# A change to a kernel

A Trainium2 kernel in raw Bass. Each change is traced through the code before it is run; then its result is given, and at the end why.

## The inputs

From the reference program:

~~~python
D_MODEL = 1024
BATCH = 1
SEQ = 512
DEPTH = 1
HG_HEADS = 4
HG_KDIM = 128
HG_VDIM = 128
HG_WIDTH = HG_HEADS * HG_VDIM
HG_FDIM = HG_HEADS * HG_KDIM
HG_CHUNK = 64
ATT_HEADS = 4
ATT_HEAD_DIM = 128
ATT_WIDTH = ATT_HEADS * ATT_HEAD_DIM
IDX_HEADS = 8
IDX_DIM = 64
INDEX_TOPK_MAX = 256
QUERY_BLOCK = 128
D_MIX = HG_WIDTH + ATT_WIDTH
ROPE_THETA = 500000.0
ROPE_FRACTION = 4
D_FF = -(-8 * D_MODEL // (3 * 256)) * 256
N_MOD = 6
EPS = 1e-6
IN_SIZES = (HG_FDIM, HG_FDIM, HG_WIDTH, HG_WIDTH,
            ATT_WIDTH, ATT_WIDTH, ATT_WIDTH,
            IDX_HEADS * IDX_DIM, IDX_DIM, IDX_HEADS)
D_IN = sum(IN_SIZES)
kernel_name = "hymba_hgrn2_dsa_block"
_drawn_inputs = setup_inputs
def setup_inputs(seed: int = 0) -> dict:
    key = jax.random.key(seed)
    ks = jax.random.split(key, 20)
    nrm = lambda k, shape, s: jax.random.normal(k, shape, jnp.float32) * s
    gain = lambda k, shape: 1.0 + 0.02 * jax.random.normal(k, shape, jnp.float32)
    x = nrm(ks[0], (BATCH, SEQ, D_MODEL), 1.0)
    c = nrm(ks[1], (BATCH, D_MODEL), 1.0)
    positions = (jnp.arange(SEQ, dtype=jnp.int32)[None, :]
                 + jax.random.randint(ks[2], (BATCH, 1), 0, 4096, dtype=jnp.int32))
    return {
        "x": x,
        "c": c,
        "positions": positions,
        "w_ada": nrm(ks[3], (DEPTH, D_MODEL, N_MOD * D_MODEL), 0.5 * D_MODEL ** -0.5),
        "b_ada": nrm(ks[4], (DEPTH, N_MOD * D_MODEL), 0.01),
        "norm_pre_mix": gain(ks[5], (DEPTH, D_MODEL)),
        "norm_post_mix": gain(ks[6], (DEPTH, D_MODEL)),
        "norm_pre_ffn": gain(ks[7], (DEPTH, D_MODEL)),
        "norm_post_ffn": gain(ks[8], (DEPTH, D_MODEL)),
        "w_in": nrm(ks[9], (DEPTH, D_MODEL, D_IN), D_MODEL ** -0.5),
        "hgrn_lower_bound": nrm(ks[10], (DEPTH + 1, HG_FDIM), 1.0),
        "hgrn_out_norm": gain(ks[11], (DEPTH, HG_WIDTH)),
        "idx_k_norm_w": gain(ks[12], (DEPTH, IDX_DIM)),
        "idx_k_norm_b": nrm(ks[13], (DEPTH, IDX_DIM), 0.02),
        "w_out": nrm(ks[14], (DEPTH, D_MIX, D_MODEL), D_MIX ** -0.5),
        "w_ffn_in": nrm(ks[15], (DEPTH, D_MODEL, 2 * D_FF), D_MODEL ** -0.5),
        "w_ffn_out": nrm(ks[16], (DEPTH, D_FF, D_MODEL), D_FF ** -0.5),
    }
def setup_inputs(seed=0):
    import zlib
    import numpy as np
    out = dict(_drawn_inputs(seed))
    spreads = {}
    factors = {'b_ada': 3.092,
     'norm_pre_mix': 4.832,
     'norm_post_mix': 8.0,
     'norm_pre_ffn': 22.583,
     'norm_post_ffn': 35.699,
     'hgrn_out_norm': 8.0,
     'idx_k_norm_w': 8.0,
     'idx_k_norm_b': 8.0}
    for name, (base, spread) in spreads.items():
        noise = np.random.default_rng([zlib.crc32(name.encode()), seed]).standard_normal(out[name].shape)
        drawn = base * np.exp(spread * noise) if base else spread * noise
        out[name] = __import__('jax').numpy.asarray(drawn.astype(out[name].dtype))
    for name, factor in factors.items():
        out[name] = (out[name] * factor).astype(out[name].dtype)
    return out
~~~

## The kernel

This version passes the check below. Parts that the changes do not touch are left out, as marked.

~~~python
from contextlib import ExitStack
import numpy as np
import concourse.bass as bass
from concourse import mybir
P = 128
D_MODEL = 1024
SEQ = 512
HG_HEADS = 4
ATT_HEADS = 4
HEAD = 128
IDX_HEADS = 8
IDX_DIM = 64
# ... lines 13 to 16 left out
KT = D_MODEL // P
TT = SEQ // P
FT = D_FF // P
COL_Q, COL_F, COL_I, COL_G = 0, 512, 1024, 1536
COL_AQ, COL_AK, COL_AV, COL_IQ, COL_IK = 2048, 2560, 3072, 3584, 4096
IK_COLS = IDX_DIM + IDX_HEADS
D_IN = COL_IK + IK_COLS
G_HG, G_ATT, G_OUT, G_FIN, G_FOUT = 8, 24, 36, 44, 88
N_GROUPS = G_FOUT + FT
U_HG, U_ATT, U_OUT, U_FIN, U_FOUT = (2, 2, 2, 2), (6, 6, 6), (10, 10, 10, 6), (12, 12, 12, 8), (23, 23, 23, 19)
# ... lines 27 to 36 left out
C_BADA, C_PRE_MIX, C_PRE_FFN, C_ONORM, C_LB = 0, 48, 56, 64, 68
N_PRM = 76
def build(nc, x, c, positions, w_ada, b_ada, norm_pre_mix, norm_post_mix, norm_pre_ffn, norm_post_ffn, w_in,
# ... lines 40 to 44 left out
    with ctx:
        def sb(name, cols, dt=f32, parts=P):
            return ctx.enter_context(nc.sbuf_tensor(name, [parts, cols], dt))
        def sem(name):
            return ctx.enter_context(nc.semaphore(name))
        h_hi, h_lo = sb("h_hi", KT * SEQ, f32r), sb("h_lo", KT * SEQ, f32r)
        w_raw = [sb(f"w_raw{s}", 1024) for s in range(4)]
        w_hi = [sb(f"w_hi{s}", 1024, f32r) for s in range(4)]
        w_lo = [sb(f"w_lo{s}", 1024, f32r) for s in range(4)]
        mix = sb("mix", KT * SEQ)
        act = sb("act", FT * SEQ)
        res = sb("res", 5376)
        score = sb("score", 1152)
        bias = sb("bias", 1280)
        rope = sb("rope", 2048)
        adaw = sb("adaw", 4 * ADA_COLS)
# ... lines 61 to 67 stand in the diff
        dup = sb("dup", P)
        swap_idx = sb("swap_idx", P)
        prm_rows = sb("prm_rows", P)
        c_rows = sb("c_rows", P, parts=KT)
        prm = sb("prm", N_PRM)
        rc = sb("rc", 4)
        knorm = sb("knorm", 2)
        mod = sb("mod", 48)
# ... lines 76 to 80 left out
        eps = sb("eps", 1)
        w_tok = sb("w_tok", IDX_HEADS * TT)
        ss, rstd = sb("ss", 16), sb("rstd", 8)
        top8 = sb("top8", 24)
        mx, nmx, rs, ri = sb("mx", TT), sb("nmx", TT), sb("rs", TT), sb("ri", TT)
        def part(t, at, n=SEQ):
            return t[:, at:at + n]
        f_, q_sig, q_raw, g_sig, g_raw, q_f, k_b, tot, i_t, i_tok, o_sq, o_rstd, o_n = (
            part(act, n * SEQ) for n in range(13))
        att_hg = act[:, 13 * SEQ:13 * SEQ + 2560]
        at_diag = att_hg.rearrange("p (c x) -> p c x", x=SEQ + P)[:, :, 0:P]
        xn = part(act, 0, TT * D_MODEL)
# ... lines 93 to 99 stand in the diff
        ang = [part(score, 0), part(score, SEQ), part(bias, P), part(bias, P + SEQ)]
        pos_i, pos, turn_fix = part(gate_ffn, 0), part(gate_ffn, SEQ), part(act, 10240)
        f_w, g_w = part(act, 9216), part(act, 9728)
        xr = part(res, 0, TT * D_MODEL)
        iq = part(res, 0, 2048)
        ik, ikw, r_tmp = part(res, 2048), part(res, 2560), part(res, 3072)
        r_tmp2 = part(res, 4608)
# ... lines 107 to 112 left out
        gate_mix = part(score, 0, 1024)
# ... lines 114 to 123 left out
        ps = [ctx.enter_context(nc.psum_tensor(f"ps{b}", [P, SEQ], f32)) for b in range(8)]
# ... lines 125 to 139 left out
        w_loaded = [sem(f"w_loaded{s}") for s in range(4)]
        hi_ok, lo_ok, group_done = sem("hi_ok"), sem("lo_ok"), sem("group_done")
        idx_done, idx_raw = sem("idx_done"), sem("idx_raw")
        ang_step, sin_ok = sem("ang_step"), sem("sin_ok")
        ss_ok, ln_ok, rstd_ok, xn_ok = sem("ss_ok"), sem("ln_ok"), sem("rstd_ok"), sem("xn_ok")
        xt_mm, h32_even, h32_odd, hhi_ok, hlo_ok = (sem(n) for n in (
# ... lines 146 to 157 left out
        lvl_ready, lvl_mm, lvl_out, tot_ok = sem("lvl_ready"), sem("lvl_mm"), sem("lvl_out"), sem("tot_ok")
        o_mm, osq_ok, oss_mm, oln_ok, ors_ok, on_ok, hg_out = (sem(n) for n in (
            "o_mm", "osq_ok", "oss_mm", "oln_ok", "ors_ok", "on_ok", "hg_out"))
# ... lines 161 to 167 stand in the diff
        h_free = sem("h_free")
        silu_done, act_ok = [sem(f"silu_done{v}") for v in range(2)], [sem(f"act_ok{v}") for v in range(2)]
        stored = sem("stored")
# ... lines 171 to 173 left out
        def _(sp):
# ... lines 175 to 178 left out
            for t in range(TT):
                sp.dma_start(xr[:, t * D_MODEL:(t + 1) * D_MODEL], x[0, t * P:(t + 1) * P, :]).then_inc(x_loaded[t], 16)
# ... lines 181 to 188 left out
            def load_idx(k):
                slot = k % 4
                sp.dma_start(w_raw[slot][:, 0:IDX_COLS],
                             w_in[0][k * P:(k + 1) * P, COL_IQ:COL_IQ + IDX_COLS]).then_inc(w_loaded[slot], 16)
            load_start_ada(0)
            load_start_ada(1)
            rows = [(C_BADA, b_ada, 48), (C_PRE_MIX, norm_pre_mix, 8), (C_PRE_FFN, norm_pre_ffn, 8),
# ... lines 196 to 211 left out
            sp.wait_ge(xt_mm, 2 * TT)
            load_start_ada(4)
            load_start_ada(5)
            for k in (4, 5):
                sp.wait_ge(lo_ok, k - 3)
# ... lines 217 to 265 left out
            sp.dma_start(sum_gate_mix[0:1, :], b_ada[0:1, 2 * D_MODEL:3 * D_MODEL]).then_inc(mix_bias, 16)
# ... lines 267 to 281 left out
            sp.dma_start(gate_mix, norm_post_mix.broadcast_to([P, D_MODEL])).then_inc(post_loaded, 16)
            sp.dma_start(gate_ffn[:, :], norm_post_ffn.broadcast_to([P, D_MODEL])).then_inc(post_loaded, 16)
# ... lines 284 to 298 left out
            for t in range(TT):
                sp.dma_start(xr[:, t * D_MODEL:(t + 1) * D_MODEL], x[0, t * P:(t + 1) * P, :]).then_inc(x_again, 16)
            sp.wait_ge(ffn_zero, 1)
            sp.dma_start(sum_gate_ffn[0:1, :], b_ada[0:1, 5 * D_MODEL:6 * D_MODEL]).then_inc(ffn_bias, 16)
            def load_fin(i):
                for u, (tile, half) in enumerate(((0, 0), (0, 1), (1, 0), (1, 1))):
                    wait_apart(lo_ok, i * 4 + (G_FIN - 3 + u))
# ... lines 306 to 311 left out
            with sp.Fori(0, FT // 4) as i:
                for u in range(4):
                    wait_apart(lo_ok, i * 4 + (G_FOUT - 3 + u))
                    load_rows(w_ffn_out, i * 4 + u, u)
# ... lines 316 to 325 stand in the diff
            def step(ins):
                steps[0] += 1
                ins.then_inc(const_step, 1)
                pool.wait_ge(const_step, steps[0])
            step(pool.memset(ones[:, :], 1.0))
            step(pool.memset(eps[:, :], EPS))
            step(pool.affine_select(out=ident[:, :], in_=ones[:, :], compare_op=ALU.is_equal, fill=0.0, base=0,
# ... lines 333 to 338 left out
            for lo in range(2):
                v = swap_idx[:, :].rearrange("p (b n) -> p b n", b=2)[:, :, 8 * lo:8 * lo + 8]
                step(pool.affine_select(out=v, in_=v, compare_op=ALU.not_equal, fill=1.0, base=0 if lo else -8,
                                        pattern=[[-IDX_DIM, 2], [-1, 8]], channel_multiplier=1))
            step(pool.memset(bias_t[0], 0.0))
            step(pool.affine_select(out=bias_t[0], in_=bias_t[0], compare_op=ALU.is_ge, fill=NEG, base=0,
                                    pattern=[[-1, P]], channel_multiplier=1))
# ... lines 346 to 352 stand in the diff
                step(pool.affine_select(out=m, in_=m, compare_op=ALU.is_ge, fill=0.0, base=0,
# ... lines 354 to 366 stand in the diff
            pool.wait_ge(ada_used, START_ADA)
            pool.wait_ge(sin_ok, 4)
# ... lines 369 to 372 left out
        def _(sc):
            def split_hi(slot, use, free, n=1024):
                sc.wait_ge(w_loaded[slot], use * 16 + 16)
# ... lines 376 to 381 stand in the diff
                          ACT.Silu).then_inc(silu_ok, 1)
            def row_stats(seen, t):
# ... lines 384 to 395 stand in the diff
                              bias=eps[:, :]).then_inc(ln_ok, 1)
# ... lines 397 to 413 stand in the diff
                sc.wait_ge(xt_mm, 2 * t + 1)
                sc.activation(xt.rearrange("p (k s) -> p k s", k=KT)[:, 0:4, t * P:(t + 1) * P],
                              ps[2 * (t % 3)][:, :].rearrange("p (k s) -> p k s", k=4), ACT.Copy).then_inc(xt_low, 1)
            row_stats(0, 0)
            row_stats(0, 1)
            row_stats(0, 2)
# ... lines 420 to 426 left out
            def copy_rows(pair):
# ... lines 428 to 430 left out
                sc.activation(ada_rows[:, :], ps[7][:, :], ACT.Copy).then_inc(start_rows, 1)
            def split_h(k):
                sc.wait_ge(h32_ok, k + 1)
                sc.activation(h_hi[:, k * SEQ:(k + 1) * SEQ], xt[:, k * SEQ:(k + 1) * SEQ],
                              ACT.Copy).then_inc(hhi_ok, 1)
# ... lines 436 to 453 left out
            for at, n in enumerate(IDX_ORDER):
                rows = IK_COLS if n == 4 else P
                if n == IDX_ORDER[-1]:
                    sc.wait_ge(group_done, G_HG)
                else:
                    sc.wait_ge(idx_done, at + 1)
                sc.activation(ikw[0:rows, :] if n == 4 else iq[:, n * SEQ:(n + 1) * SEQ], ps[n][0:rows, :],
                              ACT.Copy).then_inc(idx_raw, 1)
            split_hi(2, U_HG[2], G_HG - 1)
            sc.wait_ge(wt_mm, 1)
            sc.activation(w_tok[:, :], ps[4][:, 0:IDX_HEADS * TT], ACT.Copy,
                          scale=float(IDX_HEADS ** -0.5 * IDX_DIM ** -0.5)).then_inc(wt_ok, 1)
# ... lines 466 to 468 left out
            sc.activation(relu[1][0:IDX_DIM, :], ps[7][0:IDX_DIM, :], ACT.Ln, scale=1.0 / IDX_DIM,
                          bias=eps[0:IDX_DIM, :]).then_inc(ikln, 1)
# ... lines 471 to 495 left out
            def level_32(h):
# ... lines 497 to 502 left out
                for j in range(4):
                    rows = slice(32 * j, 32 * j + 32)
# ... lines 505 to 560 left out
            sc.activation(ik, ps[7][:, :], ACT.Copy).then_inc(ik_ok, 1)
# ... lines 562 to 573 left out
            def split_x_hi(k):
                tile_k = slice(k * SEQ, (k + 1) * SEQ)
                sc.activation(h_hi[:, tile_k], mix[:, tile_k], ACT.Copy).then_inc(xs_hi, 1)
            def att_body(h, last):
# ... lines 578 to 583 left out
                sc.activation(av_tok, ps[6][:, :], ACT.Copy).then_inc(v_ok, 1)
                def put_pt(t):
                    sc.wait_ge(pt_mm, h * 4 + (t + 1))
                    sc.activation(pt.rearrange("p (s t) -> p s t", s=TT)[:, 0:t + 1, t * P:(t + 1) * P],
                                  ps[4 + t % 2][:, 0:P * (t + 1)].rearrange("p (s t) -> p s t", s=t + 1),
                                  ACT.Copy).then_inc(pt_ok, 1)
                for t in range(TT):
                    sc.wait_ge(nm_ok, h * 4 + (t + 1))
                    sc.activation(probs[t], probs[t], ACT.Exp, bias=nmx[:, t:t + 1], scale=float(HEAD ** -0.5),
                                  accum_out=rs[:, t:t + 1]).then_inc(exp_ok, 1)
# ... lines 594 to 607 left out
            att_body(ATT_HEADS - 1, True)
            for k in range(4, KT):
# ... lines 610 to 631 stand in the diff
                sc.wait_ge(yln_ok, n + 1)
                sc.activation(rstd[:, 4 + t:5 + t], rstd[:, 4 + t:5 + t], ACT.Exp, scale=-0.5).then_inc(yrs_ok, 1)
# ... lines 634 to 645 stand in the diff
            with sc.Fori(0, FT // 2) as i:
                for u in range(4):
                    if u < 2:
                        split_hi(u + 2, i + U_FIN[u + 2], i * 4 + (G_FIN + u - 1))
                    else:
                        split_hi(u - 2, i + (U_FIN[u - 2] + 1), i * 4 + (G_FIN + u - 1))
                    if u % 2 == 0:
                        sc.wait_ge(group_done, i * 4 + (G_FIN + u + 1))
                        sc.activation(silu_g[u // 2], ps[u][:, :], ACT.Silu).then_inc(silu_done[u // 2], 1)
            nc.scalar.preload_act_table_set("natural_log_exp_and_others")
            with sc.Fori(0, FT // 4) as i:
# ... lines 657 to 663 stand in the diff
            def wait_apart(s, value):
                ve.wait_ge(s, value)
                ve.sem_inc(ve_waits, 1)
# ... lines 667 to 672 stand in the diff
                part_k = slice(k * SEQ, (k + 1) * SEQ)
                V.tensor_tensor(h_lo[:, part_k], mix[:, part_k], h_hi[:, part_k].bitcast(f32),
                                ALU.subtract).then_inc(xs_ok, 1)
# ... lines 676 to 678 left out
            c3 = float(np.float32(two_pi - c1 - c2))
            steps = [0]
            def astep(ins):
# ... lines 682 to 687 stand in the diff
                                rstd[:, t:t + 1], None, ALU.mult).then_inc(xn_ok, 1)
            def angles(kind, second_half):
                a, turns = ang[2 * kind + 1], ang[2 * kind]
# ... lines 691 to 704 left out
            def add_sum(h, n):
# ... lines 706 to 716 left out
                else:
                    V.scalar_tensor_tensor(out=total, in0=w, scalar=silu, in1=total, op0=ALU.mult,
                                           op1=ALU.add).then_inc(sum_used, 1)
            def add_tail(k):
                ve.wait_ge(tail_loaded, k * 16 + 16)
                V.tensor_copy(silu_k[:, :], silu_pad[:, ds(k * 32, 1)]).then_inc(tail_k, 1)
                ve.wait_ge(tail_k, k + 1)
                ve.wait_ge(sum_used, k + SUMS)
                V.scalar_tensor_tensor(out=sum_gate_ffn, in0=tail_slot, scalar=silu_k[:, :], in1=sum_gate_ffn,
# ... lines 726 to 747 stand in the diff
                              ps[2 * (t % 3) + 1][:, :].rearrange("p (k s) -> p k s", k=4)).then_inc(xt_high, 1)
            norm_rows(0, 0)
            norm_rows(0, 1)
            copy_xt_high(0)
            norm_rows(0, 2)
# ... lines 753 to 759 left out
            V.tensor_tensor(lb_diff[:, :], prm[:, C_LB:C_LB + 4], prm[:, C_LB + 4:C_LB + 8],
                            ALU.subtract).then_inc(lbd_ok, 1)
# ... lines 762 to 766 left out
            def start_mods(pair):
                ve.wait_ge(start_cols, pair + 1)
                two = slice(2 * pair, 2 * pair + 2)
                V.tensor_tensor(mod[:, 0:16].rearrange("p (a j) -> p a j", a=2)[:, :, two],
                                ps[6][:, 0:4].rearrange("p (a j) -> p a j", a=2),
                                prm[:, 0:16].rearrange("p (a j) -> p a j", a=2)[:, :, two],
                                ALU.add).then_inc(start_mod, 1)
# ... lines 774 to 778 left out
            def feature_in(k):
                xk = xt[:, k * SEQ:(k + 1) * SEQ]
                V.tensor_scalar(xk, xk, scale_mix[:, k:k + 1], mod[:, k:k + 1], ALU.mult, ALU.add).then_inc(h32_ok, 1)
            def feature_lo(k):
                ve.wait_ge(hhi_ok, k + 1)
                V.tensor_tensor(h_lo[:, k * SEQ:(k + 1) * SEQ], xt[:, k * SEQ:(k + 1) * SEQ],
                                h_hi[:, k * SEQ:(k + 1) * SEQ].bitcast(f32), ALU.subtract).then_inc(hlo_ok, 1)
# ... lines 786 to 872 left out
            def hg_body(h):
# ... lines 874 to 894 left out
                for st in range(LEVELS):
# ... lines 896 to 936 left out
                    elif st in (0, 2, 5, 9):
                        at, slot = {0: (5, 1), 2: (6, 2), 5: (7, 3), 9: (8, 0)}[st]
# ... lines 939 to 955 left out
            def att_body(h, first, last):
# ... lines 957 to 973 left out
                for t in range(TT):
                    wait_apart(lg_mm, h * 4 + (t + 1))
                    V.tensor_tensor_reduce(out=probs[t], in0=ps[2 + t % 2][:, 0:P * (t + 1)], in1=bias_t[t], scale=1.0,
                                           scalar=TAKEN, op0=ALU.add, op1=ALU.max,
                                           accum_out=mx[:, t:t + 1]).then_inc(lg_ok, 1)
# ... lines 979 to 1000 left out
                if last:
                    ve.wait_ge(post_loaded, 32)
                    for b in range(2):
                        ve.wait_ge(gate_mm, b + 1)
                        V.tensor_tensor(gate_mix[:, b * SEQ:(b + 1) * SEQ], ps[2 + b][:, :],
                                        gate_mix[:, b * SEQ:(b + 1) * SEQ], ALU.mult).then_inc(gate_ok, 1)
                    ve.wait_ge(ada_sum, 1)
                    V.tensor_tensor(mod[:, 24:40], ps[6][:, 0:16], prm[:, 24:40], ALU.add).then_inc(mod_ok, 1)
# ... lines 1009 to 1013 left out
            att_body(ATT_HEADS - 1, False, True)
            ve.wait_ge(mod_ok, 1)
# ... lines 1016 to 1034 stand in the diff
                split_lo(G_OUT + k, k % 4)
# ... lines 1036 to 1049 stand in the diff
                ve.wait_ge(group_done, i * 4 + (G_FIN + 2 * v + 2))
                V.tensor_tensor(act[:, ds(i * 2 * SEQ + v * SEQ, SEQ)], silu_g[v], ps[2 * v + 1][:, :],
                                ALU.mult).then_inc(act_ok[v], 1)
# ... lines 1053 to 1063 left out
            def split_act(k, slot):
                at = slice(slot * SEQ, (slot + 1) * SEQ)
                if isinstance(k, int) and k < 4:
                    ve.wait_ge(h_free, k + 1)
                else:
                    ve.wait_ge(group_done, k + (G_FOUT - 3))
                V.tensor_copy(h_hi[:, at], act[:, ds(k * SEQ, SEQ)]).then_inc(xs_hi, 1)
                ve.wait_ge(xs_hi, k + (KT + 1))
                V.tensor_tensor(h_lo[:, at], act[:, ds(k * SEQ, SEQ)], h_hi[:, at].bitcast(f32),
                                ALU.subtract).then_inc(xs_ok, 1)
# ... lines 1074 to 1076 left out
            for b in range(2):
                ve.wait_ge(gate_mm, b + 3)
                V.tensor_tensor(gate_ffn[:, b * SEQ:(b + 1) * SEQ], ps[4 + b][:, :],
                                gate_ffn[:, b * SEQ:(b + 1) * SEQ], ALU.mult).then_inc(gate_ok, 1)
# ... lines 1081 to 1092 left out
            with ve.Fori(1, FT // 4) as i:
                for u in range(4):
                    split_act(i * 4 + u, u)
                    split_lo(i * 4 + (G_FOUT + u), u)
            for k in range(FT // 4 * 4, FT):
                split_act(k, k % 4)
# ... lines 1099 to 1105 stand in the diff
            def feature_step(k, slot, bank, rows=P, freeing=False):
                wh = w_hi[slot][:, k * rows:(k + 1) * rows]
                wl = w_lo[slot][:, k * rows:(k + 1) * rows]
                hh, hl = h_hi[:, k * SEQ:(k + 1) * SEQ], h_lo[:, k * SEQ:(k + 1) * SEQ]
                for n, (a, b) in enumerate(((wh, hh), (wh, hl), (wl, hh))):
                    last = mm(ps[bank][0:rows, :], a, b, start=(k == 0 and n == 0), stop=(k == KT - 1 and n == 2))
                if k == KT - 1:
                    last.then_inc(group_done, 1)
                elif freeing:
                    last.then_inc(h_free, 1)
            def feature_group(g, slot, bank, rows=P, h_count=None, freeing=False):
                te.wait_ge(lo_ok, g + 1)
                for k in range(KT):
                    if h_count is not None:
                        te.wait_ge(hlo_ok, h_count + k + 1)
                    feature_step(k, slot, bank, rows, freeing and k < 4)
            def row_tile(slot, x_slot, t, first=False, last_one=False):
                at = x_slot * SEQ + t * P
                xh, xl = h_hi[:, at:at + P], h_lo[:, at:at + P]
                for b in range(2):
                    wh, wl = (w[slot][:, b * SEQ:(b + 1) * SEQ] for w in (w_hi, w_lo))
                    for n, (a, w) in enumerate(((xh, wh), (xh, wl), (xl, wh))):
                        last = mm(ps[2 * t + b][:, :], a, w, start=(first and n == 0), stop=(last_one and n == 2))
                return last
            def row_group(g, slot, x_slot, count, first=False):
                te.wait_ge(lo_ok, g + 1)
                te.wait_ge(xs_ok, count)
                for t in range(TT):
# ... lines 1134 to 1149 stand in the diff
            def ada_mm(bank, strip, k, w, first, last_one):
                return mm(ps[bank][strip * 32:(strip + 1) * 32, :], silu_pad[:, k * 32:(k + 1) * 32], w, start=first,
                          stop=last_one)
# ... lines 1153 to 1160 left out
            for t in range(TT):
                te.wait_ge(xn_ok, t + 1)
                if t == 3:
                    te.wait_ge(xt_low, 1)
                for half in range(2):
                    if t == 3 and half:
                        te.wait_ge(xt_high, 1)
                    for k in range(4):
                        at = t * D_MODEL + (4 * half + k) * P
                        last = nc.tensor.transpose(ps[2 * (t % 3) + half][:, k * P:(k + 1) * P], xn[:, at:at + P],
                                                   ident[:, :])
                    last.then_inc(xt_mm, 1)
# ... lines 1173 to 1186 left out
            def idx_high(k, groups):
                slot = k % 4
                hh = h_hi[:, k * SEQ:(k + 1) * SEQ]
                for n in groups:
                    if n == IDX_ORDER[0]:
                        te.wait_ge(lo_ok, k + 1)
                        te.wait_ge(hhi_ok, k + 1)
                    rows = IK_COLS if n == 4 else P
                    for i, w in enumerate((w_hi, w_lo)):
                        mm(ps[n][0:rows, :], w[slot][:, n * P:n * P + rows], hh, start=(k == 0 and i == 0), stop=False)
            def idx_low(k):
                slot = k % 4
                te.wait_ge(hlo_ok, k + 1)
                for n in IDX_ORDER:
                    rows = IK_COLS if n == 4 else P
# ... lines 1202 to 1251 left out
            def gate_rows(total, bank, b):
                mm(ps[bank + b][:, :], ones[:, :], total[:, b * SEQ:(b + 1) * SEQ], start=True,
                   stop=True).then_inc(gate_mm, 1)
# ... lines 1255 to 1283 left out
            def score_mm(n):
                t, h = n // IDX_HEADS + 1, n % IDX_HEADS
                rows = slice(IDX_DIM * (h % 2), IDX_DIM * (h % 2) + IDX_DIM)
# ... lines 1287 to 1296 left out
            def hg_body(h, last_head):
                def level(st):
# ... lines 1299 to 1304 left out
                    if st < 7:
                        ahead = 32 if st == 6 else 0
                        for t in range(TT):
                            for j in (0, 2) if st == 6 else range(4):
                                at = t * P + 32 * j
# ... lines 1310 to 1358 left out
            def att_body(h, first, last):
# ... lines 1360 to 1380 left out
                for t in range(TT):
                    last_mm = nc.tensor.transpose(ps[6][:, t * P:(t + 1) * P], av[:, t * P:(t + 1) * P], ident[:, :])
                last_mm.then_inc(v_mm, 1)
# ... lines 1384 to 1387 left out
                for t in range(TT):
# ... lines 1389 to 1396 left out
                    for s in range(t + 1):
                        last_mm = nc.tensor.transpose(ps[4 + t % 2][:, s * P:(s + 1) * P],
                                                      probs[t][:, s * P:(s + 1) * P], ident[:, :])
                    last_mm.then_inc(pt_mm, 1)
# ... lines 1401 to 1407 left out
                for t in range(TT):
                    te.wait_ge(pt_ok, h * 4 + (t + 1))
                    for s in range(t + 1):
                        last_mm = mm(ps[7][:, t * P:(t + 1) * P], av_tok[:, s * P:(s + 1) * P],
                                     pt[:, s * SEQ + t * P:s * SEQ + (t + 1) * P], start=(s == 0), stop=(s == t))
                    last_mm.then_inc(pv_mm, 1)
# ... lines 1414 to 1420 left out
            for k in range(4):
                for t in range(1, TT):
                    last = row_tile(k, k, t, first=(k == 0))
# ... lines 1424 to 1448 stand in the diff
                    feature_group(i * 4 + (G_FIN + u), u, u, freeing=last and u == 3)
            fin_pass(0, True)
# ... lines 1451 to 1453 left out
            gate_rows(sum_gate_ffn, 4, 0)
            gate_rows(sum_gate_ffn, 4, 1)
            fin_pass(FT // 2 - 1, False, True)
            te.wait_ge(lo_ok, G_FOUT + 1)
            te.wait_ge(xs_ok, KT + 1)
# ... lines 1459 to 1465 left out
            last.then_inc(group_done, 1)
            for k in range(1, 4):
                row_group(G_FOUT + k, k, k, KT + k + 1)
            full = (FT - 4) // 4
# ... lines 1470 to 1480 left out
    for at, dim in ((0, HEAD), (2, IDX_DIM)):
# ... lines 1482 to 1502 left out
~~~

## The check

Each version is built for the chip and then run in the instruction-level simulator with its race detector on. The run must end, and the outputs must be finite and agree with the reference within bounds. A version can fail by a data race, a semaphore race, a deadlock, NaN or inf, wrong values, a read of memory that it has not written, or a refusal by the build. The simulator fills memory that was never written with NaN and refuses most reads of bytes that still belong to an earlier tile.

## Change 1, to the kernel above

~~~diff
--- before.py
+++ after.py
@@ -61,7 +61,8 @@
         ada_rows = sb("ada_rows", ADA_COLS)
         silu_pad = sb("silu_pad", KT * 32)
         gate_ffn = sb("gate_ffn", D_MODEL)
-        masks = sb("masks", 5 * P)
+        first_hi, first_lo = sb("first_hi", 1024, f32r), sb("first_lo", 1024, f32r)
+        mask = sb("mask", P)
         block_masks = sb("block_masks", 6 * 32)
         ident = sb("ident", P)
         ones = sb("ones", P)
@@ -93,7 +94,7 @@
         xt = part(mix, 0, KT * SEQ)
         junk_x = part(res, 4096, 1024)
         h32 = [part(act, n) for n in (4096, 4608, 9728, 10752)]
-        junk = part(act, 5120, 1024)
+        junk, junk_rows = part(act, 5120, 1024), part(act, 8704, 1024)
         y_tmp = [part(act, 6144), part(act, 6656)]
         sum_gate_mix, sum_gate_ffn = part(act, 10240, D_MODEL), part(res, 4096, D_MODEL)
         sum_shift, sum_scale = part(act, D_MODEL, D_MODEL), part(act, 2 * D_MODEL, D_MODEL)
@@ -161,7 +162,8 @@
         a_raw, a_swap, a_t, a_rope, v_mm, v_ok = (sem(n) for n in ("a_raw", "a_swap", "a_t", "a_rope", "v_mm", "v_ok"))
         lg_mm, lg_ok, nm_ok, exp_ok, ri_ok, p_ok, pt_mm, pt_ok, pv_mm, att_out = (sem(n) for n in (
             "lg_mm", "lg_ok", "nm_ok", "exp_ok", "ri_ok", "p_ok", "pt_mm", "pt_ok", "pv_mm", "att_out"))
-        raw_taken, tile_done, yb_ok = sem("raw_taken"), sem("tile_done"), sem("yb_ok")
+        raw_taken, half_done, tile_done, yb_ok = sem("raw_taken"), sem("half_done"), sem("tile_done"), sem("yb_ok")
+        xn_half = sem("xn_half")
         gate_mm, gate_ok = sem("gate_mm"), sem("gate_ok")
         xs_hi, xs_ok = sem("xs_hi"), sem("xs_ok")
         ysq_ok, yln_ok, yrs_ok, yt_ok, res_ok = (sem(n) for n in ("ysq_ok", "yln_ok", "yrs_ok", "yt_ok", "res_ok"))
@@ -316,10 +318,14 @@
             for k in range(FT // 4 * 4, FT):
                 sp.wait_ge(lo_ok, G_FOUT - 3 + k)
                 load_rows(w_ffn_out, k, k % 4)
-            for t in range(TT):
+            for t in range(TT - 1):
                 sp.wait_ge(res_ok, 8 + 2 * (t + 1))
                 sp.dma_start(out[0, t * P:(t + 1) * P, :], xr[:, t * D_MODEL:(t + 1) * D_MODEL]).then_inc(stored, 16)
-            sp.wait_ge(stored, 16 * TT)
+            for b in range(2):
+                sp.wait_ge(res_ok, 15 + b)
+                sp.dma_start(out[0, (TT - 1) * P:TT * P, b * SEQ:(b + 1) * SEQ],
+                             xr[:, (2 * TT - 2 + b) * SEQ:(2 * TT - 1 + b) * SEQ]).then_inc(stored, 16)
+            sp.wait_ge(stored, 16 * (TT + 1))
         @block.gpsimd
         def _(pool):
             steps = [0]
@@ -346,7 +352,7 @@
             pool.memset(top8[:, :], 0.0).then_inc(consts, 1)
             def level_mask(n):
                 h, nb = 1 << n, P >> (n + 1)
-                m = masks[:, n * P:(n + 1) * P]
+                m = mask[:, :]
                 v = m.rearrange("p (b two h) -> p b two h", b=nb, two=2)
                 step(pool.memset(m, 1.0))
                 step(pool.memset(v[:, :, 0, :], 0.0))
@@ -354,13 +360,14 @@
                                         pattern=[[-2 * h, nb], [0, 2 * h]], channel_multiplier=1))
                 step(pool.affine_select(out=m, in_=m, compare_op=ALU.is_ge, fill=0.0, base=h - 1,
                                         pattern=[[2 * h, nb], [0, 2 * h]], channel_multiplier=-1))
-            for m in range(5):
-                level_mask(m)
             for j in range(4):
                 rows = slice(32 * j, 32 * j + 32)
                 step(pool.tensor_copy(block_masks[rows, 0:32], ident[rows, rows]))
-                step(pool.tensor_copy(block_masks[rows, 32:192].rearrange("p (m c) -> p m c", m=5),
-                                      masks[rows, :].rearrange("p (m c) -> p m c", m=5)[:, :, rows]))
+            for m in range(5):
+                level_mask(m)
+                for j in range(4):
+                    rows = slice(32 * j, 32 * j + 32)
+                    step(pool.tensor_copy(block_masks[rows, (m + 1) * 32:(m + 2) * 32], mask[rows, rows]))
             pool.sem_inc(masks_ok, 1)
             pool.wait_ge(sin_ok, 4)
             pool.memset(sum_gate_mix, 0.0).then_inc(mix_zero, 1)
@@ -376,6 +383,9 @@
                 if free is not None:
                     sc.wait_ge(group_done, free)
                 sc.activation(w_hi[slot][:, 0:n], w_raw[slot][:, 0:n], ACT.Copy).then_inc(hi_ok, 1)
+            def split_first_hi():
+                sc.wait_ge(w_loaded[0], U_FIN[0] * 16 + 16)
+                sc.activation(first_hi[:, :], w_raw[0][:, :], ACT.Copy).then_inc(hi_ok, 1)
             sc.wait_ge(c_mm, 1)
             sc.wait_ge(const_step, 4)
             sc.activation(silu_pad[:, :].rearrange("p (k m) -> p k m", k=KT)[:, :, 0], ps[6][:, 0:KT],
@@ -384,12 +394,11 @@
                 n = TT * seen + t
                 if seen:
                     sc.wait_ge(res_ok, 2 * (t + 1))
-                    sc.wait_ge(ysq_ok, 2 * min(t + 2, TT))
                 else:
                     sc.wait_ge(x_loaded[t], 16)
                 if n:
                     sc.wait_ge(ss_ok, n)
-                sc.activation(junk if seen else junk_x, xr[:, t * D_MODEL:(t + 1) * D_MODEL], ACT.Square,
+                sc.activation(junk_rows if seen else junk_x, xr[:, t * D_MODEL:(t + 1) * D_MODEL], ACT.Square,
                               accum_out=ss[:, t:t + 1]).then_inc(ss_ok, 1)
                 sc.wait_ge(ss_ok, n + 1)
                 sc.activation(rstd[:, t:t + 1], ss[:, t:t + 1], ACT.Ln, scale=1.0 / D_MODEL,
@@ -397,17 +406,16 @@
                 sc.wait_ge(ln_ok, n + 1)
                 sc.activation(rstd[:, t:t + 1], rstd[:, t:t + 1], ACT.Exp, scale=-0.5).then_inc(rstd_ok, 1)
             def norm_hi(shift_at, scale_cols):
-                for k in range(0, KT, 2):
-                    n = KT + k
-                    sc.wait_ge(xt_mm, n + 2)
-                    if k >= 4:
-                        sc.wait_ge(hlo_ok, n - 2)
-                    sc.activation(h32[(k + 1) % 4], ps[k + 1][:, :], ACT.Identity, scale=scale_cols[:, k + 1:k + 2],
-                                  bias=mod[:, shift_at + k + 1:shift_at + k + 2]).then_inc(h32_odd, 1)
-                    sc.wait_ge(h32_even, k // 2 + 1)
-                    sc.activation(h_hi[:, k * SEQ:(k + 1) * SEQ], h32[k % 4], ACT.Copy).then_inc(hhi_ok, 1)
-                    sc.wait_ge(h32_odd, k // 2 + 1)
-                    sc.activation(h_hi[:, (k + 1) * SEQ:(k + 2) * SEQ], h32[(k + 1) % 4], ACT.Copy).then_inc(hhi_ok, 1)
+                def scaled(k, dst):
+                    sc.wait_ge(xt_mm, KT + k + 1)
+                    return sc.activation(dst, ps[k][:, :], ACT.Identity, scale=scale_cols[:, k:k + 1],
+                                         bias=mod[:, shift_at + k:shift_at + k + 1])
+                for k in range(KT):
+                    if k in (3, 5, 7):
+                        if k > 3:
+                            sc.wait_ge(hlo_ok, KT + k - 3)
+                        scaled(k, h32[k % 4]).then_inc(h32_odd, 1)
+                    scaled(k, h_hi[:, k * SEQ:(k + 1) * SEQ]).then_inc(hhi_ok, 1)
             nc.scalar.preload_act_table_set("natural_log_exp_and_others")
             sc.wait_ge(const_step, 2)
             def copy_xt_low(t):
@@ -610,22 +618,25 @@
                 if k == KT - 1:
                     sc.wait_ge(att_out, ATT_HEADS)
                 split_x_hi(k)
-            def y_stats(seen, t):
+            def y_square(seen, b):
+                n = 8 * seen + b
+                if b >= 2:
+                    sc.wait_ge(ysq_ok, n - 1)
+                sc.activation(junk[:, (b % 2) * SEQ:(b % 2 + 1) * SEQ], ps[b][:, :], ACT.Square,
+                              accum_out=ss[:, 8 + b:9 + b]).then_inc(ysq_ok, 1)
+                sc.wait_ge(ysq_ok, n + 1)
+            def y_first(seen, t):
+                sc.wait_ge(half_done, TT * seen + t + 1)
+                y_square(seen, 2 * t)
+                sc.activation(ss[:, 4 + t:5 + t], ss[:, 8 + 2 * t:9 + 2 * t], ACT.Identity, scale=1.0 / D_MODEL,
+                              bias=eps[:, :]).then_inc(yb_ok, 1)
+            def y_second(seen, t):
+                n = TT * seen + t
                 if t < TT - 1:
                     sc.wait_ge(tile_done, (TT - 1) * seen + t + 1)
                 else:
                     sc.wait_ge(group_done, (G_FIN, N_GROUPS)[seen])
-                for b in (2 * t, 2 * t + 1):
-                    if b >= 2 or seen:
-                        sc.wait_ge(ysq_ok, 8 * seen + b - 1)
-                    if seen or t >= 2:
-                        sc.wait_ge(ss_ok, TT + (TT if seen else t - 1))
-                    sc.activation(junk[:, (b % 2) * SEQ:(b % 2 + 1) * SEQ], ps[b][:, :], ACT.Square,
-                                  accum_out=ss[:, 8 + b:9 + b]).then_inc(ysq_ok, 1)
-                n = TT * seen + t
-                sc.wait_ge(ysq_ok, 2 * n + 2)
-                sc.activation(ss[:, 4 + t:5 + t], ss[:, 8 + 2 * t:9 + 2 * t], ACT.Identity, scale=1.0 / D_MODEL,
-                              bias=eps[:, :]).then_inc(yb_ok, 1)
+                y_square(seen, 2 * t + 1)
                 sc.wait_ge(yb_ok, n + 1)
                 sc.activation(rstd[:, 4 + t:5 + t], ss[:, 9 + 2 * t:10 + 2 * t], ACT.Ln, scale=1.0 / D_MODEL,
                               bias=ss[:, 4 + t:5 + t]).then_inc(yln_ok, 1)
@@ -634,12 +645,12 @@
             for k in range(4, KT):
                 split_hi(k % 4, U_OUT[k % 4] + 1, G_OUT + k - 3)
             for t in range(TT):
-                if t == TT - 1:
-                    split_hi(0, U_FIN[0], G_FIN - 3)
-                y_stats(0, t)
-                if t == 0:
-                    continue
-                row_stats(1, t - 1)
+                y_first(0, t)
+                if t:
+                    row_stats(1, t - 1)
+                y_second(0, t)
+                if t == 1:
+                    split_first_hi()
             split_hi(1, U_FIN[1], G_FIN - 2)
             row_stats(1, TT - 1)
             norm_hi(24, scale_ffn)
@@ -657,7 +668,8 @@
                 for n, slot in enumerate((2, 3, 0, 1)):
                     split_hi(slot, i + (U_FOUT[slot] + n // 2), i * 4 + (G_FOUT - 1 + n))
             for t in range(TT):
-                y_stats(1, t)
+                y_first(1, t)
+                y_second(1, t)
         @block.vector
         def _(ve):
             V = nc.vector
@@ -667,6 +679,10 @@
             def split_lo(g, slot, n=1024):
                 ve.wait_ge(hi_ok, g + 1)
                 V.tensor_tensor(w_lo[slot][:, 0:n], w_raw[slot][:, 0:n], w_hi[slot][:, 0:n].bitcast(f32),
+                                ALU.subtract).then_inc(lo_ok, 1)
+            def split_first_lo():
+                ve.wait_ge(hi_ok, G_FIN + 1)
+                V.tensor_tensor(first_lo[:, :], w_raw[0][:, :], first_hi[:, :].bitcast(f32),
                                 ALU.subtract).then_inc(lo_ok, 1)
             def split_x_lo(k):
                 ve.wait_ge(xs_hi, k + 1)
@@ -682,6 +698,13 @@
                 steps[0] += 1
                 ins.then_inc(ang_step, 1)
                 ve.wait_ge(ang_step, steps[0])
+            def norm_last_rows():
+                t = TT - 1
+                ve.wait_ge(rstd_ok, 2 * TT)
+                for b, done in enumerate((xn_half, xn_ok)):
+                    V.tensor_scalar(xn[:, (2 * t + b) * SEQ:(2 * t + b + 1) * SEQ],
+                                    xr[:, (2 * t + b) * SEQ:(2 * t + b + 1) * SEQ],
+                                    rstd[:, t:t + 1], None, ALU.mult).then_inc(done, 1)
             def norm_rows(seen, t):
                 ve.wait_ge(rstd_ok, TT * seen + t + 1)
                 V.tensor_scalar(xn[:, t * D_MODEL:(t + 1) * D_MODEL], xr[:, t * D_MODEL:(t + 1) * D_MODEL],
@@ -726,22 +749,29 @@
                                        op0=ALU.mult, op1=ALU.add).then_inc(sum_used, 1)
             ve.wait_ge(consts, 1)
             def norm_features(shift_at, scale_cols):
+                by_vector, by_scalar = (0, 1, 2, 4, 6), (3, 5, 7)
+                def full(k):
+                    ve.wait_ge(xt_mm, KT + k + 1)
+                    if k >= 4:
+                        ve.wait_ge(hlo_ok, KT + k - 3)
+                    V.tensor_scalar(h32[k % 4], ps[k][:, :], scale_cols[:, k:k + 1],
+                                    mod[:, shift_at + k:shift_at + k + 1], ALU.mult, ALU.add).then_inc(h32_even, 1)
                 def lo(k):
+                    if k in by_vector:
+                        ve.wait_ge(h32_even, by_vector.index(k) + 1)
+                    else:
+                        ve.wait_ge(h32_odd, by_scalar.index(k) + 1)
                     ve.wait_ge(hhi_ok, KT + k + 1)
                     V.tensor_tensor(h_lo[:, k * SEQ:(k + 1) * SEQ], h32[k % 4],
                                     h_hi[:, k * SEQ:(k + 1) * SEQ].bitcast(f32), ALU.subtract).then_inc(hlo_ok, 1)
-                for k in range(0, KT, 2):
-                    n = KT + k
-                    ve.wait_ge(xt_mm, n + 1)
-                    if k >= 4:
-                        ve.wait_ge(hlo_ok, n - 3)
-                    V.tensor_scalar(h32[k % 4], ps[k][:, :], scale_cols[:, k:k + 1],
-                                    mod[:, shift_at + k:shift_at + k + 1], ALU.mult, ALU.add).then_inc(h32_even, 1)
-                    if k:
-                        lo(k - 2)
-                        lo(k - 1)
-                lo(KT - 2)
-                lo(KT - 1)
+                full(0)
+                full(1)
+                lo(0)
+                lo(1)
+                for k in range(2, KT, 2):
+                    full(k)
+                    lo(k)
+                    lo(k + 1)
             def copy_xt_high(t):
                 ve.wait_ge(xt_mm, 2 * t + 2)
                 V.tensor_copy(xt.rearrange("p (k s) -> p k s", k=KT)[:, 4:8, t * P:(t + 1) * P],
@@ -1016,19 +1046,26 @@
             V.scalar_tensor_tensor(out=scale_ffn[:, :], in0=mod[:, 32:40], scalar=1.0,
                                    in1=prm[:, C_PRE_FFN:C_PRE_FFN + KT], op0=ALU.add,
                                    op1=ALU.mult).then_inc(scale_ok, 1)
-            def post_norm(seen, t, gate):
+            def gate_rows(seen, t, gate):
+                for b in (2 * t, 2 * t + 1):
+                    n = 8 * seen + b
+                    if b == 2 * t:
+                        ve.wait_ge(half_done, TT * seen + t + 1)
+                    elif t < TT - 1:
+                        ve.wait_ge(tile_done, (TT - 1) * seen + t + 1)
+                    else:
+                        ve.wait_ge(group_done, (G_FIN, N_GROUPS)[seen])
+                    if n >= 2:
+                        ve.wait_ge(res_ok, n - 1)
+                    V.tensor_tensor(y_tmp[b % 2], ps[b][:, :], gate[:, (b % 2) * SEQ:(b % 2 + 1) * SEQ],
+                                    ALU.mult).then_inc(yt_ok, 1)
+            def add_rows(seen, t):
                 ve.wait_ge(yrs_ok, TT * seen + t + 1)
                 for b in (2 * t, 2 * t + 1):
-                    n = 8 * seen + b
-                    if n >= 2:
-                        ve.wait_ge(res_ok, n - 1)
-                    V.scalar_tensor_tensor(out=y_tmp[b % 2], in0=ps[b][:, :], scalar=rstd[:, 4 + t:5 + t],
-                                           in1=gate[:, (b % 2) * SEQ:(b % 2 + 1) * SEQ], op0=ALU.mult,
-                                           op1=ALU.mult).then_inc(yt_ok, 1)
-                for b in (2 * t, 2 * t + 1):
                     ve.wait_ge(yt_ok, 8 * seen + b + 1)
-                    V.tensor_tensor(xr[:, b * SEQ:(b + 1) * SEQ], xr[:, b * SEQ:(b + 1) * SEQ], y_tmp[b % 2],
-                                    ALU.add).then_inc(res_ok, 1)
+                    V.scalar_tensor_tensor(out=xr[:, b * SEQ:(b + 1) * SEQ], in0=y_tmp[b % 2],
+                                           scalar=rstd[:, 4 + t:5 + t], in1=xr[:, b * SEQ:(b + 1) * SEQ],
+                                           op0=ALU.mult, op1=ALU.add).then_inc(res_ok, 1)
             for k in range(4, KT):
                 split_x_lo(k)
             for k in range(4, KT):
@@ -1036,14 +1073,15 @@
             ve.wait_ge(x_again, 16 * TT)
             ve.wait_ge(gate_ok, 2)
             for t in range(TT):
-                if t == TT - 1:
-                    split_lo(G_FIN, 0)
-                post_norm(0, t, gate_mix)
+                gate_rows(0, t, gate_mix)
                 if t:
                     norm_rows(1, t - 1)
+                add_rows(0, t)
+                if t == 1:
+                    split_first_lo()
             split_lo(G_FIN + 1, 1)
-            norm_rows(1, TT - 1)
             ve.wait_ge(scale_ok, 1)
+            norm_last_rows()
             norm_features(24, scale_ffn)
             def swiglu(i, v):
                 ve.wait_ge(silu_done[v], i + 1)
@@ -1099,7 +1137,8 @@
                 split_lo(G_FOUT + k, k % 4)
             ve.wait_ge(gate_ok, 4)
             for t in range(TT):
-                post_norm(1, t, gate_ffn)
+                gate_rows(1, t, gate_ffn)
+                add_rows(1, t)
         @block.tensor
         def _(te):
             mm = nc.tensor.matmul
@@ -1134,16 +1173,29 @@
                     last = row_tile(slot, x_slot, t, first)
                 last.then_inc(group_done, 1)
             def last_rows(g0, slots, x_slots, count):
-                for t in range(TT):
+                def half_tile(n, t, b):
+                    at = x_slots[n] * SEQ + t * P
+                    xh, xl = h_hi[:, at:at + P], h_lo[:, at:at + P]
+                    wh, wl = (w[slots[n]][:, b * SEQ:(b + 1) * SEQ] for w in (w_hi, w_lo))
+                    for m, (a, w) in enumerate(((xh, wh), (xh, wl), (xl, wh))):
+                        last = mm(ps[2 * t + b][:, :], a, w, start=False, stop=(n == 3 and m == 2))
+                    return last
+                for n in range(4):
+                    te.wait_ge(lo_ok, g0 + n + 1)
+                    te.wait_ge(xs_ok, count + n + 1)
+                    first, second = half_tile(n, 0, 0), half_tile(n, 0, 1)
+                first.then_inc(half_done, 1)
+                second.then_inc(tile_done, 1)
+                for t in range(1, TT):
                     for n in range(4):
-                        if t == 0:
-                            te.wait_ge(lo_ok, g0 + n + 1)
-                            te.wait_ge(xs_ok, count + n + 1)
-                        last = row_tile(slots[n], x_slots[n], t, last_one=(n == 3))
+                        last = half_tile(n, t, 0)
+                    last.then_inc(half_done, 1)
+                    for n in range(4):
+                        last = half_tile(n, t, 1)
                         if t == TT - 1:
                             last.then_inc(group_done, 1)
-                        elif n == 3:
-                            last.then_inc(tile_done, 1)
+                    if t < TT - 1:
+                        last.then_inc(tile_done, 1)
             def transpose_tile(k, t):
                 return nc.tensor.transpose(ps[k][:, t * P:(t + 1) * P],
                                            xn[:, t * D_MODEL + k * P:t * D_MODEL + (k + 1) * P], ident[:, :])
@@ -1424,25 +1476,35 @@
                 last.then_inc(group_done, 1)
             last_rows(G_OUT + 4, range(4), range(4, 8), 4)
             te.wait_ge(xn_ok, 2 * TT - 2)
-            for k in range(4):
+            te.wait_ge(yt_ok, 2 * TT)
+            for k in range(KT):
                 for t in range(2):
                     transpose_tile(k, t)
             te.wait_ge(xn_ok, 2 * TT - 1)
-            for k in range(KT - 2):
-                for t in range(2 if k < 4 else 0, TT - 1):
-                    transpose_tile(k, t)
-            te.wait_ge(xn_ok, 2 * TT)
             for k in range(KT):
-                for t in range(TT - 1 if k < KT - 2 else 0, TT):
-                    last = transpose_tile(k, t)
-                last.then_inc(xt_mm, 1)
+                transpose_tile(k, 2)
+            te.wait_ge(xn_half, 1)
+            for k in range(KT):
+                if k == 4:
+                    te.wait_ge(xn_ok, 2 * TT)
+                transpose_tile(k, TT - 1).then_inc(xt_mm, 1)
             def fin_pass(i, first, last=False):
                 if first:
                     te.wait_ge(lo_ok, G_FIN + 2)
                     for k in range(KT):
-                        te.wait_ge(hlo_ok, KT + max(k + 1, 2))
-                        feature_step(k, 0, 0)
-                        feature_step(k, 1, 1)
+                        hh, hl = h_hi[:, k * SEQ:(k + 1) * SEQ], h_lo[:, k * SEQ:(k + 1) * SEQ]
+                        cols = slice(k * P, (k + 1) * P)
+                        for u in range(2):
+                            te.wait_ge(hhi_ok, KT + (max(k, u) + 1))
+                            if k == 0:
+                                te.wait_ge(h32_even, u + 1)
+                            mm(ps[u][:, :], (first_hi, w_hi[1])[u][:, cols], hh, start=(k == 0), stop=False)
+                            mm(ps[u][:, :], (first_lo, w_lo[1])[u][:, cols], hh, start=False, stop=False)
+                        te.wait_ge(hlo_ok, KT + k + 1)
+                        for u in range(2):
+                            last_mm = mm(ps[u][:, :], (first_hi, w_hi[1])[u][:, cols], hl, start=False, stop=(k == KT - 1))
+                            if k == KT - 1:
+                                last_mm.then_inc(group_done, 1)
                 for u in range(2 if first else 0, 4):
                     if not first:
                         te.wait_ge(act_ok[u // 2], i)
~~~

### Trace

**Step 1. Hunks in order.**
- SBUF: `masks` (5*P) goes; `first_hi`, `first_lo` (1024 f32r) and `mask` (P) come.
- `junk_rows` = act 8704..9727.
- New semaphores `half_done`, `xn_half`.
- Output store: tile 3 is split in two; `stored` ends at 80.
- Mask building on gpsimd: one `mask` buffer, with block copies after each level.
- `split_first_hi` reads `w_raw[0]`.
- `row_stats`: one `ysq_ok` wait goes and the scratch changes.
- `norm_hi`: scalar writes `h_hi` straight from `ps[k]`.
- `y_stats` becomes `y_square`, `y_first`, `y_second`; the scalar tile loop is reordered.
- Vector: `split_first_lo`, `norm_last_rows`, new `norm_features`; `post_norm` becomes `gate_rows` and `add_rows`.
- Tensor: `last_rows` by half tile; transposes wait `yt_ok`; `fin_pass` uses the first_* tiles.

**Step 2. Space.** FT = 22, so `act` is 45056 B. Adding in bytes: h_hi/h_lo 32768, twelve w tiles 49152, mix 16384, act 45056, res 21504, score 4608, bias 5120, rope 8192 give 182784. `ada_rows` takes all of `ps[7]`, so ADA_COLS is 512: adaw 8192, ada_rows 2048. With silu_pad 1024, gate_ffn 4096, first_* 8192, mask 512, block_masks 768 and six 512 B tiles, the sum is 210688. The printed small tiles add about 908, giving 211596. The usable space is about 208 KiB. Lines 76 to 80 are unprinted; about 1.2 KB remains for them. The total is tight, but nothing printed exceeds it.

**Step 3. Masks.** Is `mask` rewritten before it is copied? Each `step` waits `const_step` for its own instruction, including the four copies. Level m+1's memset therefore follows the completed copies of level m. Columns (m+1)*32 run from 32 to 192, as before. This is sound.

**Step 4. First group weights.** `load_fin(0)` loads slot 0 after `lo_ok` 41, when group 40's raw use is over. `split_first_hi` raises `hi_ok` to 45 after y_second(0,1), and `split_first_lo` waits 45 and raises `lo_ok` to 45. The next slot 0 load waits `lo_ok` 45. Group 44 no longer writes `w_hi[0]`, so dropping the `group_done` 41 wait is harmless. Vector's wait on `hi_ok` 45 follows add_rows(0,1), whose `yrs_ok` 2 comes from y_second(0,1), so no cycle forms.

**Step 5. Counts in `last_rows`.** Per call, `half_done` rises 4 times, `tile_done` 3 and `group_done` 4. Waits for seen=0 and t=0..3 are half_done 1..4, tile_done 1..3 and group_done 44; for seen=1 they are 5..8, 4..6 and N_GROUPS. On the last tile, half 0 of all four slots precedes half 1, so each slot's `group_done` comes after its last use.

**Step 6. Could the two engines deadlock in the tile loop?** Scalar at t=1: y_first(0,1), then row_stats(1,0) waiting `res_ok` 2, then y_second(0,1). Vector at t=1: gate_rows(0,1) waits `tile_done`, norm_rows(1,0) waits `rstd_ok` 5, and add_rows(0,1) waits `yrs_ok` 2. `res_ok` 2 came from add_rows(0,0), which needs only `yrs_ok` 1 from scalar. The chain moves forward. At t=3 the same holds with res_ok 6, rstd_ok 7 and yrs_ok 4.

**Step 7. Bank sharing between scalar and vector.** The old `post_norm` waited `yrs_ok` before reading `ps[b]`, hence after both squares. Before it reads `ps[2t]`, the new `gate_rows` waits:
`ve.wait_ge(half_done, TT * seen + t + 1)`.
`y_first` waits that same count and reads `ps[2t]` in `y_square`. Both engines are released by one increment and read all partitions of one bank. The Trainium skill's PSUM page counts ScalarE read against VectorE read on one bank and quadrant as a `PSUM_COLLISION`. The same shape appears in the new `norm_features`: `full(0)` and `scaled(0, h_hi)` both wait `xt_mm` 9 and read `ps[0]`. Whether the check reports a read against a read is not certain, so a conflict involving a write matters more.

**Step 8. What orders the transposes after the reads of `ps[6]` and `ps[7]`?** Tensor does:
`te.wait_ge(xn_ok, 2 * TT - 2)`, `te.wait_ge(yt_ok, 2 * TT)`, then `for k in range(KT): for t in range(2): transpose_tile(k, t)`.
This writes banks 0 to 7. `yt_ok` 8 is raised by vector's gate_rows(0,3) at b=7. Its waits are half_done 4, res_ok 5, group_done 44 and res_ok 6. `res_ok` 6 comes from add_rows(0,2), which waited `yrs_ok` 3, meaning y_second(0,2). That covers scalar's squares of banks 0 to 5.

Scalar's remaining work is y_first(0,3) with y_square(0,6) on `ps[6]`, row_stats(1,2), then y_second(0,3) with y_square(0,7) on `ps[7]`. Does `xn_ok` 6 cover them? It is norm_rows(1,1), run during vector's t=2 and needing `rstd_ok` 6 from row_stats(1,1), which precedes y_second(0,2). It does not.

The next tensor wait, `xn_ok` 7, needs row_stats(1,2), but it comes after the t=0,1 transposes. Even it precedes y_square(0,7) on scalar. Nothing on the tensor queue waits `ysq_ok` or `yrs_ok` here.

**Step 9. Did the old code have this order?** It transposed only k<4 after `xn_ok` 6, and those banks' squares were over. Its `xn_ok` 7 came from norm_rows(1,2), after post_norm(0,3) had waited `yrs_ok` 4. The new vector order puts norm_rows(1,2) before add_rows(0,3), so that cover is gone.

**Step 10. How near in time?** From `res_ok` 6, scalar may run row_stats(1,2) (a 1024-column Square, Ln, Exp) and then read `ps[7]`; vector has at least gate b=7 left before `yt_ok` 8. Tensor then reaches `ps[7]` after 14 transposes. The spans may touch. With or without actual overlap, tensor's write to `ps[7]` and scalar's read of `ps[7]` have no chain of semaphores between them. If the write came first, ysq for tile 3 would be wrong.

**Step 11. Remaining places.** In `norm_features`, h32 slot reuse waits hlo_ok KT+k-3 on both engines: for k=4 that is 9, so lo(0) is done. The order full(0), full(1), lo(0), lo(1), full(2), lo(2), lo(3) agrees with by_vector indices 1 to 5 and scalar's 3, 5, 7. `junk_rows` ends at 9728, where h32[2] begins, and misses `xn` and `y_tmp`. In `fin_pass`, writing `ps[0]` waits hhi_ok 9 and h32_even 1, and `ps[1]` waits hhi_ok 10 and h32_even 2, covering both readers. `norm_last_rows` raises `xn_half` and `xn_ok` 8 correctly. The stores wait res_ok 15 and 16.

**Step 12. Weighing.** Counts, deadlock and values on an ordered schedule hold. The missing order between y_square(0,6) and y_square(0,7) and the transposes into `ps[6]` and `ps[7]` exists on every schedule, and a race detector would be expected to report it. The shared-bank reads of step 7 are a second path to the same letter, possibly met earlier. Wrong values would need the overlap to occur or the write to come first. A PSUM data race is forecast.

Verdict before the run: it fails with a data race (chance of passing: 9 in 100).

### Result

The version failed with a data race.

~~~text
PsumBankConflict: PSUM bank conflict (core 0): Activation READ(ps0) and the earlier DVE READ(ps0) both use PSUM bank 0, partitions 0-31, and nothing orders them: the earlier instruction is DVE instruction #560 and engine Activation is only synchronized with DVE instructions through #559.
Prior Instruction I-2536 : DVE TensorTensor wait:S[half_done]>=1 out=[dt.float32@act_set+6144:[[11264, 128], [1, 512]]] in=[dt.float32@ps0_set:[[512, 128], [1, 512]], dt.float32@score_set:[[1152, 128], [1, 512]]] op=AluOpType.mult  update:S[yt_ok]++1
Current Instruction I-1071 : ACT Activation wait:S[half_done]>=1 out=[dt.float32@act_set+5120:[[11264, 128], [1, 512]], dt.float32@ss_set+8:[[16, 128], [1, 1]]] in=[dt.float32@ps0_set:[[512, 128], [1, 512]], 0, 1, 0] func=ActivationFunctionType.Square  update:S[ysq_ok]++1
~~~

## Trying a fix

Step 7 found it: DVE TensorTensor in `gate_rows` and ACT Square in `y_square` both wait `half_done` >= 1 and read ps0. A repair must order each pair. Squares first also closes step 8, through `yt_ok`; step 7's `full`/`scaled` pairs need the same.

~~~diff
--- before.py
+++ after.py
@@ -752,5 +752,5 @@
                 by_vector, by_scalar = (0, 1, 2, 4, 6), (3, 5, 7)
                 def full(k):
-                    ve.wait_ge(xt_mm, KT + k + 1)
+                    ve.wait_ge(hhi_ok, KT + k + 1)
                     if k >= 4:
                         ve.wait_ge(hlo_ok, KT + k - 3)
@@ -1050,10 +1050,5 @@
                 for b in (2 * t, 2 * t + 1):
                     n = 8 * seen + b
-                    if b == 2 * t:
-                        ve.wait_ge(half_done, TT * seen + t + 1)
-                    elif t < TT - 1:
-                        ve.wait_ge(tile_done, (TT - 1) * seen + t + 1)
-                    else:
-                        ve.wait_ge(group_done, (G_FIN, N_GROUPS)[seen])
+                    ve.wait_ge(ysq_ok, n + 1)
                     if n >= 2:
                         ve.wait_ge(res_ok, n - 1)
~~~

`ysq_ok` n + 1 puts every square, and through it the matmuls, before the gate read; `yt_ok` 8 then covers the squares of `ps[6]` and `ps[7]` before the transposes. `hhi_ok` does likewise in `full`. No cycle appears: `row_stats(1, t - 1)` needs `res_ok` from the tile before, and `hhi_ok` 13 and 15 need only earlier `hlo_ok` counts. The remaining risk is a hidden fault around `junk_rows` or an unprinted line. Chance of passing: 83 in 100.

The patched version passed the check.

The run passed, bearing out the order; the patched version was not run on a chip. The patch cures the pair reported; the step 8 and `norm_features` parts were not tested alone. It gives up any overlap of the two readers in one bank: in the first pass, from tile 1 on, odd-bank gates now follow `row_stats(1, t - 1)`. Against "need only earlier `hlo_ok` counts": `if k > 3` lets `hhi_ok` reach 13 without an `hlo_ok` wait; 15 needs `hlo_ok` 10.

## Why change 1 failed

A wait that releases two readers after the producer does not order them against each other. The Trainium skill's PSUM page bars two engines from one bank and quadrant at once, reads against reads included; it measured a ScalarE read with a VectorE read returning wrong data, so on a chip these reads could return wrong data when they overlap. Before the change `post_norm` waited `yrs_ok`, which follows both squares, the Ln and the Exp.

The trace in hindsight. The forecast of a data race was right, and step 7 names the pair that was reported. That step left open whether the check reports a read against a read; the result settles that it does. Step 12 ranked the transposes first and these reads as "a second path to the same letter, possibly met earlier"; the reads were met first.

The fault of step 8 recounts correctly in the failing version, though no run reported it. The patched version lacks it, because `yt_ok` 8 now implies `ysq_ok` 8. The `norm_features` pair of step 7 is ordered there by `hhi_ok`.

Step 2 rested on left-out lines for the last small tiles; the build reached simulation.

To carry over. When a change lets an engine access a PSUM bank earlier, check that semaphores order the access against the other engines' accesses to that bank and quadrant, reads included; a shared wait on the producer does not order the two readers.
